# A change to a kernel

A Trainium2 kernel in raw Bass. Each change is traced through the code before it is run; then its result is given, and at the end why.

## The inputs

From the reference program:

~~~python
D_MODEL = 1024
BATCH = 1
SEQ = 512
DEPTH = 1
GRID_W = 64
CTX_LEN = 256
FF_HALF = 2816
F_GROUPS = 4
F_GROUP_DIM = 128
F_WIDTH = F_GROUPS * F_GROUP_DIM
M_HEADS = 4
M_HEAD_DIM = 256
M_WIDTH = M_HEADS * M_HEAD_DIM
CONV_K = 3
CHUNK = 128
N_ADA = 9
EPS = 1e-6
COL_F = 0
COL_Q = COL_F + F_WIDTH
COL_K = COL_Q + M_WIDTH
COL_V = COL_K + M_WIDTH
COL_O = COL_V + M_WIDTH
COL_GATES = COL_O + M_WIDTH
COL_BR = COL_GATES + 4 * M_HEADS
IN_WIDTH = COL_BR + 2 * D_MODEL
DN_HEADS = 8
DN_HEAD_DIM = 128
DN_DIM = DN_HEADS * DN_HEAD_DIM
DN_CHUNK = 64
CONV_WIDTH = 4
SGU_GROUPS = 8
SGU_GROUP_DIM = 128
SGU_DIM = SGU_GROUPS * SGU_GROUP_DIM
SGU_CHUNK = 128
N_GROUPS = 4
EXPERTS_PER_GROUP = 4
N_EXPERTS = N_GROUPS * EXPERTS_PER_GROUP
TOP_K_IN_GROUP = 2
EXPERT_FF = 256
DEEPNORM_ALPHA = (2.0 * DEPTH) ** 0.25
DEEPNORM_BETA = (8.0 * DEPTH) ** -0.25
LN_EPS = 1e-5
NORM_EPS = 1e-6
PROJ_SIZES = (3 * DN_DIM, DN_DIM, DN_HEADS, DN_HEADS, 2 * SGU_DIM, D_MODEL, D_MODEL)
def setup_inputs(seed=0):
    out = dict(first_inputs(seed))
    for name, value in second_inputs(seed + 1).items():
        if name != "x":
            out[name + "_2"] = value
    return out
def setup_inputs(seed=0):
    import zlib
    import numpy as np
    out = dict(_drawn_inputs(seed))
    spreads = {}
    factors = {'conv_b': 36.957,
     'head_g': 2.782,
     'sgu_ln_g_2': 5.486,
     'sgu_ln_b_2': 30.532,
     'router_group_b_2': 6.702,
     'router_expert_b_2': 29.398,
     'ln2_b_2': 2.851,
     'dn_norm_g_2': 2.803,
     'spatial_b_2': 2.76}
    for name, (base, spread) in spreads.items():
        noise = np.random.default_rng([zlib.crc32(name.encode()), seed]).standard_normal(out[name].shape)
        drawn = base * np.exp(spread * noise) if base else spread * noise
        out[name] = __import__('jax').numpy.asarray(drawn.astype(out[name].dtype))
    for name, factor in factors.items():
        out[name] = (out[name] * factor).astype(out[name].dtype)
    return out
~~~

## The kernel

This version passes the check below. Parts that the changes do not touch are left out, as marked.

~~~python
import contextlib
import numpy as np
import concourse.bass as bass
from concourse import mybir
F32 = mybir.dt.float32
F32R = mybir.dt.float32r
ALU = mybir.AluOpType
ACT = mybir.ActivationFunctionType
ds = bass.ds
P = 128
D = 1024
KT = D // P
T = 512
TC = 256
W = T + TC
# ... lines 16 to 40 left out
TMP = CONST + 4608
MAIN = TMP + 5 * W * 4 + 1024
# ... lines 43 to 59 left out
START = {}
_at = 0
for _n, _s, _f in STREAM:
    START[_n] = (_at, _at + _s)
# ... lines 64 to 68 left out
    def __init__(self, e, name):
        self.e, self.nc, self.name, self.used = e, e.nc, name, []
    def sem(self, name):
        s = self.nc.alloc_semaphore(f"{self.name}_{name}")
        self.used.append(s)
        return s
    def sb(self, name, shape, offset, dt=F32):
        size = int(np.prod(shape[1:])) * 4
        assert offset + size <= LIMIT, (self.name, name, offset + size - LIMIT)
        return self.nc.alloc_sbuf_tensor_at(f"{self.name}_{name}", shape, dt, offset=offset)
# ... lines 79 to 103 left out
    at = 0
# ... lines 105 to 122 left out
    sp, e.loaded_upto = (e.loaded_upto, min(upto + 2, NSLOTS)), max(e.loaded_upto, min(upto + 2, NSLOTS))
    return sp, pool
def feed_sp(e, sp, span):
    tiles = {n: f for n, _, f in STREAM}
    def load(name, i, p, g, ihalf, ghalf):
        sp.wait_ge(e.w_split, g - 1)
        src = e.dram[name]
        sp.dma_start(e.raw[p][:, 0:tiles[name] * P],
                     src[i] if isinstance(i, int) else src[ds(i, 1)].rearrange("a p n -> p (a n)")
                     ).then_inc(e.w_landed[p], 16)
    slots(sp, *span, load)
# ... lines 134 to 154 left out
def pe_feature_major(e, p, kt, ntile, xh, xl, ctx, between=None, ready=None, half=None):
    done = None
# ... lines 157 to 163 left out
        at = (n * kt + k) * P
        done = three_pass(e, e.bank[2 * p + n][:, :], e.whi[p][:, at:at + P], e.wlo[p][:, at:at + P],
                          xh[:, k, 0:T], xl[:, k, 0:T], k == 0, k == kt - 1)
# ... lines 167 to 176 left out
    done = None
    for t in range(NCH + (NCC if ctx else 0)):
        bank = e.bank[2 * p + t // 2] if t < NCH else e.bank[4 + p]
# ... lines 180 to 187 left out
def parts_of(w):
    return [(slice(0, T), 0)] + ([(slice(T, W), 1)] if w == W else [])
NSTRIP = 4
# ... lines 191 to 194 left out
    def __init__(self, e):
        self.e, self.st = e, Stage(e, "cond")
        self.SC = self.st.sb("sc", [P, KT, 32], MAIN + 141312)
        self.PS = self.st.sb("ps", [P, 2], MAIN + 142336)
        self.ring = [self.st.sb(f"ring{r}", [P, KT * SLOT], MAIN + r * 8192) for r in range(PER_STEP)]
        self.part = [self.st.sb(f"part{r}", [P, SLOT], TMP + 4 * W * 4 + r * SLOT * 4) for r in range(4)]
        self.landed = [self.st.sem(f"landed{r}") for r in range(PER_STEP)]
        self.used, self.parted, self.turned, self.mixed, self.chain = (
            self.st.sem(n) for n in ("used", "parted", "turned", "mixed", "chain"))
        self.steps = (ADA * D // SLOT - EARLY) // PER_STEP
        assert EARLY + PER_STEP * self.steps == ADA * D // SLOT
# ... lines 206 to 217 left out
        at = PARAM_AT["b_ada"] + 2 * n0
# ... lines 219 to 222 left out
        e, V = self.e, self.e.nc.vector
# ... lines 224 to 270 left out
class FirstNorm:
    def __init__(self, e, uh, ul):
        self.e, self.uh, self.ul = e, uh, ul
        e.cond = Conditioning(e)
        self.st = st = Stage(e, "n1")
# ... lines 276 to 326 left out
    def act(self, act):
# ... lines 328 to 354 left out
        for k in range(KT):
# ... lines 356 to 358 left out
            for c, s in parts_of(W):
                last = nc.scalar.activation(self.t[k % 4][:, c], self.x[:, k, c], ACT.Identity,
                                            scale=e.gs[:, 0, k, s:s + 1], bias=e.mods[:, k, s:s + 1])
# ... lines 362 to 369 left out
        V = nc.vector
# ... lines 371 to 406 left out
class RunningSum:
    def __init__(self, e, st, w, squares):
        self.e, self.squares = e, squares
        if squares:
            self.sq = [st.sb(f"run_sq{r}", [P, w], TMP + r * W * 4) for r in range(2)]
            self.squared = st.sem("run_squared")
        self.acc = st.sb("run_acc", [P, w], TMP + 4 * W * 4)
        self.summed = st.sem("run_summed")
# ... lines 415 to 428 left out
class NormFront:
    def __init__(self, e, name, w, y, uh, ul, seg, acc=None, post=None, pre=None, rstd=None, store=None):
        self.e, self.st, self.w, self.y, self.uh, self.ul = e, Stage(e, name), w, y, uh, ul
        self.acc, self.post, self.pre, self.store, self.rstd = acc, post, pre, store, rstd
        self.after = e.summed if e.block is not None else None
# ... lines 434 to 443 left out
        bank = self.e.bank[(4, 6)[n] + s]
# ... lines 445 to 502 left out
    def dve(self, dve):
        nc, e, y = self.e.nc, self.e, self.y
        def scale(k, gain, j, done, n):
# ... lines 506 to 539 left out
        if self.pre is not None:
            scale(0, e.gs, self.pre, self.normed, 1)
            for k in range(KT):
# ... lines 543 to 546 left out
                dve.wait_ge(self.hi_ready, k + 1)
# ... lines 548 to 557 left out
def strips(ap):
    return ap.rearrange("p (b c) -> p b c", c=NSTRIP * 64)
class NormSums:
    def __init__(self, e, name, w, y, x, j, temps_at, pick_at, banks, x_in):
        self.e, self.st, self.w, self.y, self.x, self.j, self.x_in = e, Stage(e, name), w, y, x, j, x_in
        self.acc = {q: self.st.sb(f"acc_{q}", [P, w], TMP + m * W * 4) for m, q in enumerate(SUMS)}
        self.tmp = {q: [self.st.sb(f"tmp_{q}{r}", [P, w], temps_at + (2 * m + r) * w * 4) for r in range(2)]
# ... lines 565 to 572 stand in the diff
    def out(self, q, j):
        return self.e.bank[self.banks[q]][32 * j:32 * j + 32, 0:self.w // NSTRIP]
    def act(self, act, k, written):
        nc, r = self.e.nc, k % 2
        if k == 0:
            act.wait_ge(*self.x_in)
# ... lines 579 to 590 stand in the diff
            dve.wait_ge(*self.x_in)
# ... lines 592 to 600 stand in the diff
        dve.wait_ge(self.x_squared, k + 1)
        dve.wait_ge(self.z_squared, k + 1)
        dve.wait_ge(self.crossed, k + 1)
        if k >= 2:
            dve.wait_ge(self.summed, k - 1)
# ... lines 606 to 608 left out
        last.then_inc(self.summed, 1)
    def pe(self, pe):
        nc, e = self.e.nc, self.e
        ready = {"xx": self.x_squared, "yy": self.y_squared, "zz": self.z_squared, "xz": self.crossed}
        pe.wait_ge(self.summed, KT - 2)
        for q in ("xx", "yy", "zz", "xz"):
            for j in range(NSTRIP):
                nc.tensor.matmul(self.out(q, j), e.mean_ones[:, 0:32], strips(self.acc[q][:, :])[:, :, 64 * j:64 * j + 64],
                                 start=True, stop=False)
        for q in ("xx", "yy", "zz", "xz"):
            pe.wait_ge(ready[q], KT)
            for j in range(NSTRIP):
                last = nc.tensor.matmul(self.out(q, j), e.mean_ones[:, 0:32],
# ... lines 622 to 715 stand in the diff
        if self.joint:
            for n in ("zz", "xz", "xx"):
                dve.wait_ge(self.sums.sum_ready[n], 1)
        link(V.tensor_tensor(self.a[:, :], bank["zz"], self.inv1[:, :], ALU.mult))
        link(V.scalar_tensor_tensor(self.b[:, :], bank["xz"], 2.0, self.a[:, :], ALU.mult, ALU.add))
        link(V.tensor_tensor(self.c[:, :], self.b[:, :], self.inv1[:, :], ALU.mult))
# ... lines 722 to 772 stand in the diff
    st = Stage(e, name)
    nc = e.nc
    hh = st.sb("hh", [P, htiles, w], hid_at, F32R)
# ... lines 776 to 778 left out
    silu_ready, hi_ready, lo_ready = (st.sem(n) for n in ("silu_ready", "hi_ready", "lo_ready"))
    running = RunningSum(e, st, w, True) if sums is None else None
    e.summed = (running.summed, KT + 1) if sums is None else None
    e.res_in = None
    ctx = w == W
    a, b = START[f"{up}0"][0], START[f"{down}1"][1]
    sp_span, pool_span = feed_ahead(e, b)
    with block_of(e) as block:
        @block.sync
        def _(sp):
# ... lines 789 to 791 left out
            if cond is not None:
                for i in range(1, cond.steps + 1):
                    feed_sp(e, sp, (fed, fed + 1))
                    if i == 1:
                        sp.wait_ge(front.normed, KT)
                    fed += 1
                    cond.sp(sp, i)
            if late_load is not None:
# ... lines 800 to 802 left out
                sp.wait_ge(e.slot_done, START[f"{up}1"][1])
                sp.dma_start(late_load[0][:, :, :], late_load[1]).then_inc(late_load[2], 16)
                sums.sp(sp)
            feed_sp(e, sp, (fed, sp_span[1]))
            if late_load is not None:
                sp.wait_ge(late_load[2], 16)
                sp.wait_ge(sums.pick_in, 16)
# ... lines 810 to 821 stand in the diff
                front.pe(pe)
            for half in range(2):
                def up_slot(nm, i, p, g, ih, gh, ready=None):
                    pe_slot_begin(e, pe, g)
                    pe_feature_major(e, p, KT, 2, uh, ul, ctx, ready=ready).then_inc(e.slot_done, 1)
                g0, g1 = START[f"{up}{half}"]
                if front is not None and half == 0:
                    slots(pe, g0, g0 + 1, lambda *s: up_slot(*s, ready=lambda k: pe.wait_ge(front.lo_ready, k + 1)))
# ... lines 830 to 926 left out
class Product:
    def __init__(self, seg, pe_body, act_body=None, dve_body=None, ready=None, act_start=None, dve_start=None,
                 sp_start=None, sp_end=None, stages=(), straight=False, pe_end=None):
        self.straight, self.pe_end = straight, pe_end
        self.seg, self.pe_body, self.act_body, self.dve_body, self.ready = seg, pe_body, act_body, dve_body, ready
        self.act_start, self.dve_start, self.sp_start, self.sp_end, self.stages = (
            act_start, dve_start, sp_start, sp_end, stages)
# ... lines 934 to 944 left out
        def body(nm, i, p, g, ih, gh, ready=None):
# ... lines 946 to 966 left out
def products(e, runs):
    sp_span, pool_span = feed_ahead(e, START[runs[-1].seg][1])
# ... lines 969 to 988 left out
        for st in r.stages:
            st.close()
def project_1(e, uh, ul, K, Q, V, XF, bias_tok, front, rows):
    st = Stage(e, "proj")
    nc = e.nc
    raw = [st.sb(f"raw{n}", [P, W], TMP + n * W * 4) for n in range(2)]
    con = [st.sb(f"con{n}", [P, W], TMP + (2 + n) * W * 4) for n in range(2)]
    bias_in, tap_done, silu_done, spilled = (st.sem(n) for n in ("bias_in", "tap_done", "silu_done", "spilled"))
    a, b = START["gates"][0], START["wxf"][1]
    GR = rows.GR
    conv_w, conv_b = PARAM_AT["conv_w"], PARAM_AT["conv_b"]
    def column(at, i, n):
        return e.params[:, at + 2 * i + n:at + 2 * i + n + 1] if isinstance(i, int) else \
            e.params[:, ds(at + n + 2 * i, 1)]
    sp_span, pool_span = feed_ahead(e, b)
# ... lines 1004 to 1020 stand in the diff
            front.pe(pe)
            def fm(ntile, ctx, ready=None):
                def body(nm, i, p, g, ih, gh):
                    pe_slot_begin(e, pe, g)
                    pe_feature_major(e, p, KT, ntile, uh, ul, ctx, ready=ready).then_inc(e.slot_done, 1)
                return body
            def tm(ctx):
                def body(nm, i, p, g, ih, gh):
                    pe_slot_begin(e, pe, g)
                    pe_token_major(e, p, 256, uh, ul, ctx).then_inc(e.slot_done, 1)
                return body
            def first_pair():
# ... lines 1033 to 1035 left out
                for k in range(KT):
                    pe.wait_ge(front.lo_ready, k + 1)
                    at = slice(k * P, (k + 1) * P)
                    for p in (g % 2, 1 - g % 2):
                        three_pass(e, e.bank[2 * p][:, :], e.whi[p][:, at], e.wlo[p][:, at], uh[:, k, 0:T], ul[:, k, 0:T],
                                   k == 0, k == KT - 1)
                        last = three_pass(e, e.bank[4 + p][:, 0:TC], e.whi[p][:, at], e.wlo[p][:, at], uh[:, k, T:W],
# ... lines 1043 to 1049 stand in the diff
                        at = slice((KT + k) * P, (KT + k + 1) * P)
                        last = three_pass(e, out, e.whi[p][:, at], e.wlo[p][:, at], uh[:, k, c], ul[:, k, c], k == 0,
                                          k == KT - 1)
                last.then_inc(e.slot_done, 1)
# ... lines 1054 to 1062 left out
        @block.scalar
        def _(act):
            g0 = START["gates"][0]
# ... lines 1066 to 1072 stand in the diff
            def features(dst, w, bias_at, conv_at, m0):
                def body(nm, i, p, g, ih, gh):
                    act.wait_ge(e.slot_done, g + 1)
                    for n in range(2):
                        last = nc.scalar.activation(raw[n][:, 0:T], e.bank[2 * p + n][:, :], ACT.Identity,
# ... lines 1078 to 1081 left out
                    last.then_inc(e.acc_free, 1)
# ... lines 1083 to 1159 left out
class Fourier:
    def __init__(self, e, XF, yh, yl, at, c_at, uh, ul):
        self.e, self.st, self.XF, self.yh, self.yl, self.uh, self.ul = e, Stage(e, "four"), XF, yh, yl, uh, ul
        sb = self.st.sb
        self.dft_t, self.dft_c = sb("dft_t", [P, 2, NCH, FH], at), sb("dft_c", [P, 3, P], c_at)
        self.AB = sb("ab", [P, 2, 4, FH], at + 16384)
        self.y = [sb(f"y{r}", [P, T], TMP + r * T * 4) for r in range(2)]
        self.const_in, self.ab_psum, self.ab_ready, self.y_psum, self.y_part, self.hi_ready, self.lo_ready, self.u_in = (
            self.st.sem(n) for n in ("const_in", "ab_psum", "ab_ready", "y_psum", "y_part", "hi_ready", "lo_ready",
                                     "u_in"))
        self.dft_in = [self.st.sem(f"dft_in{s}") for s in range(2)]
# ... lines 1171 to 1232 left out
class ScanRows:
    def __init__(self, e, GR, LF, B, RM, ZERO, MP, GC, AE):
        self.e, self.st = e, Stage(e, "rows")
        self.GR, self.LF, self.B, self.RM, self.ZERO, self.MP, self.GC, self.AE = GR, LF, B, RM, ZERO, MP, GC, AE
        self.pre_ready, self.abs_ready, self.exp_ready, self.ln_ready, self.rows_ready, self.col_psum, self.col_ready, \
            self.chain = (self.st.sem(n) for n in ("pre_ready", "abs_ready", "exp_ready", "ln_ready", "rows_ready",
                                                   "col_psum", "col_ready", "chain"))
        self.linked = 0
        self.cut = [[(slice(32 * d, 32 * d + MH), slice(c, c + P)) for c, _ in STEPS[d]] for d in range(2)]
# ... lines 1242 to 1260 left out
    def dve_sums(self, dve):
        nc, R, link = self.e.nc, 36, self.link
        GR, LF, B, RM, ZERO = self.GR, self.LF, self.B, self.RM, self.ZERO
# ... lines 1264 to 1295 left out
        for m, (rows, bank, at) in enumerate(((self.LF, 6, 0), (self.B, 6, n * R), (self.GR, 7, 0))):
# ... lines 1297 to 1308 left out
def scan(e, Q, K, V, C, S, HT, RM, LF, GC, AE, DEC, SEL, MASK, tnum_at, four):
    st = Stage(e, "scan")
# ... lines 1311 to 1315 left out
    lat = [j >= NCC for j, _ in groups]
# ... lines 1317 to 1320 left out
    again = [lat[g] and not fresh[g] for g in range(NG)]
# ... lines 1322 to 1326 left out
    sel_in, zeroed, dec_psum, dec_ready, turned, kept, bc_done, w1_done, wm_done, sw_done, kw_done, num_done, inter_done, aged, upd_done,         c_done, t_done, rd_done, h_first, h_scaled, h_again, chain = (
            st.sem(n) for n in ("sel_in", "zeroed", "dec_psum", "dec_ready", "turned", "kept", "bc_done", "w1_done",
                                "wm_done", "sw_done", "kw_done", "num_done", "inter_done", "aged", "upd_done", "c_done", "t_done", "rd_done",
                                "h_first", "h_scaled", "h_again", "chain"))
# ... lines 1331 to 1368 left out
            def spread(g):
                j, d, c, ch, end = where(g)
                if g >= 2:
                    pe.wait_ge(w1_done, g - 1)
                for h in range(MH):
                    last = nc.tensor.matmul(e.bank[g % 2][:, h * P:(h + 1) * P],
                                            SEL[32 * d:32 * d + MH, h * P:(h + 1) * P], RM[32 * d:32 * d + MH, c:c + P],
                                            start=True, stop=True)
                last.then_inc(bc_done, 1)
# ... lines 1378 to 1581 left out
    def __init__(self, e, name, x, heads, rstd, gain, gate, oh, ol, factor=None):
        self.e, self.st, self.heads, self.wide, self.factor = e, Stage(e, name), heads, D // heads, factor
        self.x, self.rstd, self.gain, self.gate, self.oh, self.ol = x, rstd, gain, gate, oh, ol
        self.stats = self.st.sb("stats", [P, NCH, heads, 6], TMP)
        self.mv = self.st.sb("mv", [P, NCH * heads, 2], TMP + 1024)
        self.ms, self.sd = (self.st.sb(n, [P, NCH * heads], TMP + 1280 + m * 128) for m, n in enumerate(("ms", "sd")))
        self.v = [self.st.sb(f"v{b}", [P, T], TMP + 1536 + b * T * 4) for b in range(2)]
        self.chain, self.ms_ready, self.sd_ready, self.scaled, self.turned, self.v_ready, self.hi_ready, self.lo_ready = (
            self.st.sem(n) for n in ("chain", "ms_ready", "sd_ready", "scaled", "turned", "v_ready", "hi_ready",
                                     "lo_ready"))
    def dve_norm(self, dve):
        nc, done = self.e.nc, [0]
# ... lines 1594 to 1660 left out
        return pe_feature_major(e, p, KT, 2, xh, xl, False, between=norm and (lambda: norm.pe(pe, i)), ready=ready)
# ... lines 1662 to 1678 left out
def product_gate(e, seg, kt, xh, xl, gate, ready=None):
# ... lines 1680 to 1689 left out
def product_gate_split(e, seg, xh, xl, gate, other, yh, yl, ready=None, pe_last=None, act_last=None):
    st = Stage(e, seg + "_s")
    nc = e.nc
    t_ready, v_ready, hi_ready = (st.sem(n) for n in ("t_ready", "v_ready", "hi_ready"))
# ... lines 1694 to 1720 left out
        return pe_feature_major(e, p, KT, 2, xh, xl, False, ready=ready)
# ... lines 1722 to 1747 left out
        return pe_feature_major(e, p, KT, 2, xh, xl, False, ready=ready)
# ... lines 1749 to 1752 left out
    st = Stage(e, seg)
# ... lines 1754 to 1783 left out
    def __init__(self, e, GR, R, SEL, COL, GL, at):
        self.e, self.st, self.GR, self.R, self.SEL, self.COL, self.GL = e, Stage(e, "drows"), GR, R, SEL, COL, GL
        self.x, self.t1, self.t2, self.zero = (self.st.sb(n, [DNH, T], at + m * T * 4)
                                               for m, n in enumerate(("x", "t1", "t2", "zero")))
        self.ea = self.st.sb("ea", [DNH, 1], at + 4 * T * 4)
        self.sel_in, self.x_ready, self.abs_ready, self.exp_ready, self.ln_ready, self.beta_ready, self.g_ready, \
            self.kd_pre, self.rows_ready, self.col_psum, self.col_ready, self.gl_ready, self.chain = (
                self.st.sem(n) for n in ("sel_in", "x_ready", "abs_ready", "exp_ready", "ln_ready", "beta_ready",
                                         "g_ready", "kd_pre", "rows_ready", "col_psum", "col_ready", "gl_ready",
                                         "chain"))
# ... lines 1794 to 1816 left out
        done = [0]
# ... lines 1818 to 1858 left out
    st = Stage(e, "proj2")
# ... lines 1860 to 1863 left out
    SS, R2, RR = (st.sb(n, [P, NCH, 2 * DNH], at + m * 256) for m, n in enumerate(("ss", "r2", "rr")))
    con_done, tap_done, silu_done, spilled, turned, kept, squared, r2_done, rr_done, chain = (
        st.sem(n) for n in ("con_done", "tap_done", "silu_done", "spilled", "turned", "kept", "squared", "r2_done",
                            "rr_done", "chain"))
# ... lines 1868 to 1873 left out
    sp_span, pool_span = feed_ahead(e, b)
# ... lines 1875 to 2402 left out
    st = Stage(e, "sguv")
# ... lines 2404 to 2408 left out
    ln_in, gelu_done, var_ready, std_ready, chain = (st.sem(n) for n in ("ln_in", "gelu_done", "var_ready", "std_ready",
                                                                        "chain"))
    a, b = START["wv2"]
    u_slots = START["wu2"]
    sp_span, pool_span = feed_ahead(e, u_slots[1])
# ... lines 2414 to 2480 left out
    def __init__(self, e, VT, UG, WS, SB, gh, gl):
        self.e, self.st = e, Stage(e, "spat")
        self.VT, self.UG, self.WS, self.SB, self.gh, self.gl = VT, UG, WS, SB, gh, gl
        self.wm = WS
        self.msk = self.st.sb("msk", [P, P], TMP + 12800)
        self.t = [self.st.sb(f"t{r}", [P, T], TMP + 4608 + r * T * 4) for r in range(2)]
        self.v = [self.st.sb(f"v{r}", [P, T], TMP + 4608 + (2 + r) * T * 4) for r in range(2)]
        self.ws_in, self.w_ready, self.mixed, self.t_ready, self.v_ready, self.hi_ready, self.lo_ready = (
            self.st.sem(n) for n in ("ws_in", "w_ready", "mixed", "t_ready", "v_ready", "hi_ready", "lo_ready"))
# ... lines 2490 to 2793 left out
    def pool(self, pool, xs, scattered):
        nc = self.e.nc
        pool.wait_ge(self.dest_ready, 1)
        pool.wait_ge(self.rec_ready, 1)
        for t in range(NCH):
            pool.wait_ge(self.late.row_ready, t + 1)
            nc.gpsimd.indirect_dma_start(out=xs, out_offset=bass.IndirectOffsetOnAxis(ap=self.dest[:, t:t + 1], axis=0),
                                         in_=self.tok[:, t, :], in_offset=None).then_inc(scattered, 16)
# ... lines 2802 to 2885 left out
def moe(e, lead, late):
# ... lines 2887 to 2927 left out
    with block_of(e) as block:
# ... lines 2929 to 3104 left out
        def _(dve):
# ... lines 3106 to 3119 left out
            def gate(x):
                b, j = x // EPG, x % EPG
                dve.wait_ge(silu_done, x + 1)
                dve.wait_ge(xb_in[b % 2], 16 * (b // 2) + 16)
                if x >= 2:
                    dve.wait_ge(pe_turn, x - 1)
                nc.vector.scalar_tensor_tensor(h[x % 2][:, :], sil[x % 2][:, :], XB[b % 2][:, D + j:D + j + 1],
                                               e.bank[x % 2][:, EFF:2 * EFF], ALU.mult, ALU.mult).then_inc(gate_done, 1)
# ... lines 3128 to 3218 left out
def layout_inputs(i):
# ... lines 3220 to 3243 left out
    pick = np.zeros((P, NSTRIP, P), np.float32)
# ... lines 3245 to 3304 left out
    sel = np.zeros((36, MH, P), np.float32)
# ... lines 3306 to 3318 left out
def setup(nc, dram):
# ... lines 3320 to 3327 left out
    def resident(n, shape):
        t = at(n, shape, off[0])
        off[0] += (int(np.prod(shape[1:])) * 4 + 31) // 32 * 32
        assert off[0] <= TMP, (n, off[0] - TMP)
        return t
# ... lines 3333 to 3339 stand in the diff
        nc.alloc_semaphore(n) for n in ("w_hi", "w_split", "slot_done", "acc_free"))
    return e
def program(nc, dram):
    e = setup(nc, dram)
    uh = nc.alloc_sbuf_tensor_at("uh_a", [P, KT, W], F32R, offset=MAIN + 24576)
    ul = nc.alloc_sbuf_tensor_at("ul_a", [P, KT, W], F32R, offset=MAIN + 49152)
# ... lines 3346 to 3348 left out
    with one_block(e):
        lat_in = Stage(e, "late_in")
        loaded = lat_in.sem("loaded")
        sums = NormSums(e, "s2", W, y, xr, 0, MAIN + 49152, TMP + 4 * W * 4, (6, 7, 1, 3), (loaded, 16))
        ffn(e, "fa", "gu_a", "dn_a", W, HTILES, uh, ul, y, MAIN + 73728, front=n1, late_load=(xr, dram["x"], loaded),
# ... lines 3354 to 3364 stand in the diff
        RM, ZERO = at("RM", [36, W], 17408), nc.alloc_sbuf_tensor_at("ZERO", [36, P], F32, offset=TMP + 5 * W * 4)
        GC, DEC, MP = at("GC", [P, (NCH + NCC) * 36], 140416), at("DEC", [P, 2, 24], 141280), at("MP", [36, 8], 141504)
        AE = at("AE", [P, 2 * (NCH + NCC) * 36], 11264)
        rows = ScanRows(e, GR, LF, B, RM, ZERO, MP, GC, AE)
        project_1(e, uh, ul, K, Q, V, XF, bias_tok, n2, rows)
    SEL, MASK = at("SEL", [36, MH * P], 8192), at("MASK", [P, 2 * P], 10240)
    C = [at(f"C{n}", [P, 2, DH + 1], 24576 + n * 2080) for n in range(2 * MH)]
    S, HT = at("S", [P, NCH, MH, P], 41216), at("HT", [P, NCH, D], 58368)
    uh, ul = at("uh_r", [P, KT, T], 24576, F32R), at("ul_r", [P, KT, T], 40960, F32R)
    yfh, yfl = at("yfh", [P, 4, T], 107520, F32R), at("yfl", [P, 4, T], 115712, F32R)
    four = Fourier(e, XF, yfh, yfl, MAIN + 74752, MAIN + 20480, uh, ul)
    with one_block(e):
# ... lines 3377 to 3386 left out
        res_in = back_in.sem("res_in")
        sums = NormSums(e, "s3", T, Y1, XR, 1, MAIN + 123904, TMP + 12288, (4, 5, 6, 7), (res_in, 16))
        out = product_out_sums(e, "w_out", yh, yl, Y1, res_in, XR, dram["h1"], START["w_four"][1], sums, mixed_ready)
        products(e, [product_act(e, "wo", uh, ul, O, ACT.Sigmoid, "bo", act_start=norm.act_norm, dve_start=norm.dve_norm,
                                 ready=lambda pe, k: pe.wait_ge(four.u_in, 32)),
                     product_act(e, "wgf", uh, ul, GF, ACT.Sigmoid, "bgf", norm=norm, norm_ready=START["wo"][1],
                                 straight=True),
                     product_act(e, "wgm", uh, ul, GM, ACT.Sigmoid, "bgm"),
# ... lines 3395 to 3402 stand in the diff
        xh, xl = at("xh", [P, KT, T], 0, F32R), at("xl", [P, KT, T], 16384, F32R)
        p3 = NormFront(e, "p3", T, Y2, xh, xl, "gates2", acc=acc, post=(2, Y1), store=dram["h1"])
        QF, KF = at("QF", [P, DNH, T], 32768), at("KF", [P, DNH, T], 49152)
        VT, KT_ = at("VTD", [P, NCH, DNH, P], 65536), at("KTD", [P, NCH, DNH, P], 81920)
# ... lines 3407 to 3409 left out
        COL, GL = at("COL", [P, NCH, 4, DNH], 125952), at("GL", [P, DNH, NCH], 126464)
# ... lines 3411 to 3414 left out
        back_in = [back.sem(f"in{k}") for k in range(4)]
        def reload(sp):
            for k in range(4):
                kk = slice(2 * k, 2 * k + 2)
                for t, src in ((xr, "uh_s"), (xrl, "ul_s")):
                    sp.dma_start(t[:, kk, :].bitcast(F32), dram[src][:, kk, :]).then_inc(back_in[k], 16)
# ... lines 3421 to 3429 left out
    with one_block(e):
# ... lines 3431 to 3439 left out
        VT, LNP = at("VT", [P, NCH, D], 114688), at("LNP", [P, 2 * D], 65536)
        UG = at("UG", [P, KT, T], 32768)
        WS, SB = at("WS", [P, D // P, P], 73728), at("SB", [P, D // P, P], 77824)
# ... lines 3443 to 3466 left out
~~~

## The check

Each version is built for the chip and then run in the instruction-level simulator with its race detector on. The run must end, and the outputs must be finite and agree with the reference within bounds. A version can fail by a data race, a semaphore race, a deadlock, NaN or inf, wrong values, a read of memory that it has not written, or a refusal by the build. The simulator fills memory that was never written with NaN and refuses most reads of bytes that still belong to an earlier tile.

## Change 1, to the kernel above

~~~diff
--- before.py
+++ after.py
@@ -565,8 +565,8 @@
                     for m, q in enumerate(SUMS)}
         self.pick = self.st.sb("pick", [P, NSTRIP * P], pick_at)
         self.banks = dict(zip(SUMS, banks))
-        self.pick_in, self.x_squared, self.y_squared, self.z_squared, self.crossed, self.summed = (
-            self.st.sem(n) for n in ("pick_in", "x_squared", "y_squared", "z_squared", "crossed", "summed"))
+        self.pick_in, self.x_squared, self.y_squared, self.gated, self.z_squared, self.crossed, self.summed = (
+            self.st.sem(n) for n in ("pick_in", "x_squared", "y_squared", "gated", "z_squared", "crossed", "summed"))
         self.sum_ready = {q: self.st.sem(f"sum_{q}") for q in SUMS}
     def sp(self, sp):
         sp.dma_start(self.pick[:, :], self.e.dram["pick"]).then_inc(self.pick_in, 16)
@@ -579,12 +579,25 @@
         if k >= 2:
             act.wait_ge(self.summed, max(1, k - 2))
         nc.scalar.activation(self.tmp["xx"][r][:, :], self.x[:, k, 0:self.w], ACT.Square).then_inc(self.x_squared, 1)
+        if k == KT - 1:
+            nc.scalar.activation(self.e.warm[:, :], self.e.eps[:, 0:1], ACT.Sqrt).then_inc(self.gated, 1)
         act.wait_ge(*written)
         nc.scalar.activation(self.tmp["yy"][r][:, :], self.y[:, k, 0:self.w], ACT.Square).then_inc(self.y_squared, 1)
+        if k == KT - 1:
+            for c, s in parts_of(self.w):
+                last = nc.scalar.activation(self.tmp["zz"][r][:, c], self.y[:, k, c], ACT.Square,
+                                            scale=self.e.gg[:, self.j, k, s:s + 1])
+            last.then_inc(self.z_squared, 1)
+            return
+        act.wait_ge(self.y_squared, k + 1)
+        self.gate(k).then_inc(self.gated, 1)
+        act.wait_ge(self.gated, k + 1)
+        nc.scalar.activation(self.tmp["zz"][r][:, :], self.y[:, k, 0:self.w], ACT.Square).then_inc(self.z_squared, 1)
+    def gate(self, k):
         for c, s in parts_of(self.w):
-            last = nc.scalar.activation(self.tmp["zz"][r][:, c], self.y[:, k, c], ACT.Square,
-                                        scale=self.e.gg[:, self.j, k, s:s + 1])
-        last.then_inc(self.z_squared, 1)
+            last = self.e.nc.scalar.activation(self.y[:, k, c], self.y[:, k, c], ACT.Copy,
+                                               scale=self.e.gg[:, self.j, k, s:s + 1])
+        return last
     def dve(self, dve, k, written):
         V, r = self.e.nc.vector, k % 2
         if k == 0:
@@ -592,9 +605,13 @@
         dve.wait_ge(*written)
         if k >= 2:
             dve.wait_ge(self.summed, max(1, k - 2))
-        for c, s in parts_of(self.w):
-            last = V.scalar_tensor_tensor(self.tmp["xz"][r][:, c], self.y[:, k, c], self.e.gg[:, self.j, k, s:s + 1],
-                                          self.x[:, k, c], ALU.mult, ALU.mult)
+        if k == KT - 1:
+            for c, s in parts_of(self.w):
+                last = V.scalar_tensor_tensor(self.tmp["xz"][r][:, c], self.y[:, k, c], self.e.gg[:, self.j, k, s:s + 1],
+                                              self.x[:, k, c], ALU.mult, ALU.mult)
+        else:
+            dve.wait_ge(self.gated, k + 1)
+            last = V.tensor_tensor(self.tmp["xz"][r][:, :], self.y[:, k, 0:self.w], self.x[:, k, 0:self.w], ALU.mult)
         last.then_inc(self.crossed, 1)
         if k == 0 or k == KT - 1:
             return
@@ -622,94 +639,93 @@
                                         strips(self.tmp[q][1][:, :])[:, :, 64 * j:64 * j + 64], start=False, stop=True)
             last.then_inc(self.sum_ready[q], 1)
 class JoinedNorm:
-    def __init__(self, e, name, sums, uh, ul, pre, ring_at, wide_at, r1_at, r12, r2, again=None, store=None, joint=True):
+    def __init__(self, e, name, sums, uh, ul, pre, g, ring_at, r1, r2, store=None, joint=True):
         self.e, self.st, self.sums, self.w, self.y, self.x = e, Stage(e, name), sums, sums.w, sums.y, sums.x
-        self.uh, self.ul, self.pre, self.again, self.store, self.joint = uh, ul, pre, again, store, joint
-        self.r12, self.r2 = r12, r2
+        self.uh, self.ul, self.pre, self.g, self.store, self.joint = uh, ul, pre, g, store, joint
+        self.r1, self.r2 = r1, r2
         w, sb, q = self.w, self.st.sb, self.w // NSTRIP
-        self.R2, self.R1 = sb("r2s", [P, w], TMP), sb("r1s", [P, w], r1_at)
+        self.R2, self.R1 = sb("r2s", [P, w], TMP), sb("r1s", [P, w], TMP + W * 4)
         self.sd1, self.inv1, self.a, self.b, self.c, self.d, self.sd2, self.inv2 = (
             sb(n, [P, q], TMP + 2 * W * 4 + m * W) for m, n in enumerate(
                 ("sd1", "inv1", "a", "b", "c", "d", "sd2", "inv2")))
-        self.inv12 = sb("inv12", [P, q], wide_at)
-        self.cg = sb("cg", [P, KT, 2], wide_at + W)
-        self.m, self.z, self.t, self.u = ([sb(f"{n}{r}", [P, w], ring_at + (2 * i + r) * w * 4) for r in range(2)]
-                                          for i, n in enumerate("mztu"))
-        (self.again_in, self.chain, self.sd1_ready, self.inv1_ready, self.mean_ready, self.sd2_ready, self.inv2_ready,
-         self.inv12_ready, self.r2_psum, self.r12_psum, self.r1_psum, self.r2_ready, self.r1_ready, self.m_ready,
-         self.z_ready, self.t_ready, self.u_ready, self.hi_ready, self.lo_ready, self.shared, self.added, self.stored
-         ) = (self.st.sem(n) for n in (
-             "again_in", "chain", "sd1_ready", "inv1_ready", "mean_ready", "sd2_ready", "inv2_ready", "inv12_ready",
-             "r2_psum", "r12_psum", "r1_psum", "r2_ready", "r1_ready", "m_ready", "z_ready", "t_ready", "u_ready",
-             "hi_ready", "lo_ready", "shared", "added", "stored"))
+        self.z, self.t, self.u = ([sb(f"{n}{r}", [P, w], ring_at + (2 * i + r) * w * 4) for r in range(2)]
+                                  for i, n in enumerate("ztu"))
+        (self.chain, self.sd1_ready, self.inv1_ready, self.mean_ready, self.sd2_ready, self.inv2_ready, self.r1_psum,
+         self.r2_psum, self.r1_ready, self.r2_ready, self.gated_last, self.z_ready, self.added, self.t_ready,
+         self.u_ready, self.hi_ready, self.lo_ready, self.stored) = (self.st.sem(n) for n in (
+             "chain", "sd1_ready", "inv1_ready", "mean_ready", "sd2_ready", "inv2_ready", "r1_psum", "r2_psum",
+             "r1_ready", "r2_ready", "gated_last", "z_ready", "added", "t_ready", "u_ready", "hi_ready", "lo_ready",
+             "stored"))
     def sp(self, sp):
-        if self.again is not None:
-            sp.wait_ge(self.e.slot_done, self.again[2])
-            sp.dma_start(self.again[0][:, :, :], self.again[1]).then_inc(self.again_in, 16)
         if self.store is not None:
-            sp.wait_ge(self.added, KT)
-            sp.dma_start(self.store, self.y[:, :, 0:T]).then_inc(self.stored, 16)
-            sp.wait_ge(self.stored, 16)
-    def spread(self, where, src, done):
-        lat, ctx = where
+            for k in range(KT):
+                sp.wait_ge(self.added, k + 1)
+                sp.dma_start(self.store[:, k, :], self.y[:, k, 0:T]).then_inc(self.stored, 16)
+    def packed(self, bank, j):
+        q = self.w // NSTRIP
+        at = j * q if len(bank) == 1 else j % 2 * q
+        return bank[j * len(bank) // NSTRIP][:, at:at + q]
+    def spread(self, bank, src, done):
         for j in range(NSTRIP):
-            sel = self.sums.pick[:, j * P:(j + 1) * P]
-            last = self.e.nc.tensor.matmul(strips(lat)[:, :, 64 * j:64 * j + 64], sel, src[:, 0:P], start=True, stop=True)
-            if self.w == W:
-                last = self.e.nc.tensor.matmul(ctx[:, 64 * j:64 * j + 64], sel, src[:, P:P + 64], start=True, stop=True)
+            last = self.e.nc.tensor.matmul(self.packed(bank, j), self.sums.pick[:, j * P:(j + 1) * P], src[:, :],
+                                           start=True, stop=True)
         last.then_inc(done, 1)
     def pe(self, pe):
         if self.joint:
             pe.wait_ge(self.sums.pick_in, 16)
+        pe.wait_ge(self.e.acc_free, self.g)
+        pe.wait_ge(self.inv1_ready, 1)
+        self.spread(self.r1, self.inv1, self.r1_psum)
         pe.wait_ge(self.inv2_ready, 1)
         self.spread(self.r2, self.inv2, self.r2_psum)
-        pe.wait_ge(self.inv12_ready, 1)
-        self.spread(self.r12, self.inv12, self.r12_psum)
+        pe.wait_ge(self.r1_ready, 1)
         pe.wait_ge(self.r2_ready, 1)
-        self.spread(self.r2, self.inv1, self.r1_psum)
-    def copy_out(self, dst, done):
-        for c, s in parts_of(self.w):
-            last = self.e.nc.scalar.activation(dst[:, c], self.r2[s], ACT.Copy)
+    def unpack(self, act, dst, bank, ready, done):
+        q, n = self.w // NSTRIP, NSTRIP // len(bank)
+        act.wait_ge(ready, 1)
+        for m, b in enumerate(bank):
+            out = dst[:, :].rearrange("p (b s c) -> p s b c", s=NSTRIP, c=64)[:, m * n:(m + 1) * n]
+            src = b[:, 0:n * q].rearrange("p (s b c) -> p s b c", s=n, c=64)
+            last = self.e.nc.scalar.activation(out, src, ACT.Copy)
         last.then_inc(done, 1)
     def act(self, act):
         nc, e, q = self.e.nc, self.e, self.w // NSTRIP
+        p = (self.g + 1) % 2
         if self.joint:
             act.wait_ge(self.sums.sum_ready["yy"], 1)
         nc.scalar.activation(self.sd1[:, :], e.bank[self.sums.banks["yy"]][:, 0:q], ACT.Sqrt, bias=e.eps[:, 0:1]
                              ).then_inc(self.sd1_ready, 1)
+        act.wait_ge(e.w_landed[p], 16 * ((self.g + 1) // 2) + 16)
+        act.wait_ge(e.slot_done, self.g)
+        nc.scalar.activation(e.whi[p][:, :], e.raw[p][:, :], ACT.Copy).then_inc(e.w_hi, 1)
         act.wait_ge(self.mean_ready, 1)
         nc.scalar.activation(self.sd2[:, :], self.d[:, :], ACT.Sqrt, bias=e.eps[:, 0:1]).then_inc(self.sd2_ready, 1)
-        act.wait_ge(self.r2_psum, 1)
-        self.copy_out(self.R2, self.r2_ready)
+        self.unpack(act, self.R1, self.r1, self.r1_psum, self.r1_ready)
+        if self.joint:
+            act.wait_ge(self.sums.y_squared, KT)
+            act.wait_ge(self.sums.z_squared, KT)
+            act.wait_ge(self.sums.crossed, KT)
+        self.sums.gate(KT - 1).then_inc(self.gated_last, 1)
+        self.unpack(act, self.R2, self.r2, self.r2_psum, self.r2_ready)
         for k in range(KT):
             act.wait_ge(self.t_ready, k + 1)
             if k >= 2:
                 act.wait_ge(self.lo_ready, k - 1)
             for c, s in parts_of(self.w):
                 last = nc.scalar.activation(self.u[k % 2][:, c], self.t[k % 2][:, c], ACT.Identity,
+                                            scale=e.gs[:, self.pre, k, s:s + 1],
                                             bias=e.mods[:, 3 * self.pre * KT + k, s:s + 1])
             last.then_inc(self.u_ready, 1)
             act.wait_ge(self.u_ready, k + 1)
             nc.scalar.activation(self.uh[:, k, :], self.u[k % 2][:, :], ACT.Copy).then_inc(self.hi_ready, 1)
-            if k == 1:
-                act.wait_ge(self.r1_psum, 1)
-                self.copy_out(self.R1, self.r1_ready)
-    def pool(self, pool):
-        pool.wait_ge(self.r2_ready, 1)
-        for k in range(KT):
-            if k >= 2:
-                pool.wait_ge(self.t_ready, k - 1)
-            self.e.nc.gpsimd.tensor_tensor(self.m[k % 2][:, :], self.x[:, k, 0:self.w], self.R2[:, :], ALU.mult
-                                           ).then_inc(self.m_ready, 1)
     def dve(self, dve):
         e, V, q, done = self.e, self.e.nc.vector, self.w // NSTRIP, [0]
         bank = {n: e.bank[b][:, 0:q] for n, b in self.sums.banks.items()}
+        p = (self.g + 1) % 2
         def link(ins):
             done[0] += 1
             ins.then_inc(self.chain, 1)
             dve.wait_ge(self.chain, done[0])
-        V.tensor_tensor(self.cg[:, :, :], e.gg[:, self.sums.j, :, :], e.gs[:, self.pre, :, :], ALU.mult
-                        ).then_inc(self.shared, 1)
         dve.wait_ge(self.sd1_ready, 1)
         V.reciprocal(self.inv1[:, :], self.sd1[:, :]).then_inc(self.inv1_ready, 1)
         dve.wait_ge(self.inv1_ready, 1)
@@ -722,51 +738,35 @@
         V.tensor_tensor(self.d[:, :], bank["xx"], self.c[:, :], ALU.add).then_inc(self.mean_ready, 1)
         dve.wait_ge(self.sd2_ready, 1)
         V.reciprocal(self.inv2[:, :], self.sd2[:, :]).then_inc(self.inv2_ready, 1)
-        dve.wait_ge(self.inv2_ready, 1)
-        V.tensor_tensor(self.inv12[:, :], self.inv1[:, :], self.inv2[:, :], ALU.mult).then_inc(self.inv12_ready, 1)
-        dve.wait_ge(self.shared, 1)
-        dve.wait_ge(self.r12_psum, 1)
+        dve.wait_ge(e.w_hi, self.g + 2)
+        V.tensor_tensor(e.wlo[p][:, :], e.raw[p][:, :], e.whi[p][:, :].bitcast(F32), ALU.subtract).then_inc(e.w_split, 1)
         def z(k):
-            for c, s in parts_of(self.w):
-                last = V.scalar_tensor_tensor(self.z[k % 2][:, c], self.y[:, k, c], self.cg[:, k, s:s + 1], self.r12[s],
-                                              ALU.mult, ALU.mult)
-            last.then_inc(self.z_ready, 1)
+            if k >= 2:
+                dve.wait_ge(self.added, k - 1)
+            if k == KT - 1:
+                dve.wait_ge(self.gated_last, 1)
+            V.tensor_tensor(self.z[k % 2][:, :], self.y[:, k, 0:self.w], self.R1[:, :], ALU.mult).then_inc(self.z_ready, 1)
         def lo(k):
             dve.wait_ge(self.hi_ready, k + 1)
             V.tensor_tensor(self.ul[:, k, :], self.u[k % 2][:, :], self.uh[:, k, :].bitcast(F32), ALU.subtract
                             ).then_inc(self.lo_ready, 1)
+        dve.wait_ge(self.r1_ready, 1)
         z(0)
         for k in range(KT):
+            dve.wait_ge(self.z_ready, k + 1)
+            V.tensor_tensor(self.y[:, k, 0:self.w], self.z[k % 2][:, :], self.x[:, k, 0:self.w], ALU.add
+                            ).then_inc(self.added, 1)
             if k + 1 < KT:
-                if k:
-                    dve.wait_ge(self.t_ready, k)
                 z(k + 1)
-            dve.wait_ge(self.z_ready, k + 1)
-            dve.wait_ge(self.m_ready, k + 1)
+            dve.wait_ge(self.added, k + 1)
+            if k == 0:
+                dve.wait_ge(self.r2_ready, 1)
             if k >= 2:
                 dve.wait_ge(self.u_ready, k - 1)
-            for c, s in parts_of(self.w):
-                last = V.scalar_tensor_tensor(self.t[k % 2][:, c], self.m[k % 2][:, c], e.gs[:, self.pre, k, s:s + 1],
-                                              self.z[k % 2][:, c], ALU.mult, ALU.add)
-            last.then_inc(self.t_ready, 1)
+            V.tensor_tensor(self.t[k % 2][:, :], self.y[:, k, 0:self.w], self.R2[:, :], ALU.mult).then_inc(self.t_ready, 1)
             if k:
                 lo(k - 1)
         lo(KT - 1)
-        dve.wait_ge(self.t_ready, KT)
-        dve.wait_ge(self.r1_ready, 1)
-        if self.again is not None:
-            dve.wait_ge(self.again_in, 16)
-        x = self.x if self.again is None else self.again[0]
-        for k in range(KT + 1):
-            if k < KT:
-                if k >= 2:
-                    dve.wait_ge(self.added, k - 1)
-                V.scalar_tensor_tensor(self.z[k % 2][:, 0:T], self.y[:, k, 0:T], e.gg[:, self.sums.j, k, 0:1],
-                                       self.R1[:, 0:T], ALU.mult, ALU.mult).then_inc(self.z_ready, 1)
-            if k:
-                dve.wait_ge(self.z_ready, KT + k)
-                V.tensor_tensor(self.y[:, k - 1, 0:T], self.z[(k - 1) % 2][:, 0:T], x[:, k - 1, 0:T], ALU.add
-                                ).then_inc(self.added, 1)
 def tile_at(t, i):
     return t[:, i, :] if isinstance(i, int) else t[:, ds(i, 1), :].rearrange("p a w -> p (a w)")
 def ffn(e, name, up, down, w, htiles, uh, ul, y, hid_at, front=None, late_load=None, cond=None, sums=None):
@@ -810,12 +810,7 @@
         @block.gpsimd
         def _(pool):
             pool.wait_ge(e.w_split, 2)
-            if front is not None and cond is None:
-                feed_pool(e, pool, (pool_span[0], pool_span[0] + 1))
-                front.pool(pool)
-                feed_pool(e, pool, (pool_span[0] + 1, pool_span[1]))
-            else:
-                feed_pool(e, pool, pool_span)
+            feed_pool(e, pool, (pool_span[0] + (front is not None and cond is None), pool_span[1]))
         @block.tensor
         def _(pe):
             if front is not None:
@@ -1004,17 +999,17 @@
     with block_of(e) as block:
         @block.sync
         def _(sp):
+            feed_sp(e, sp, (sp_span[0], sp_span[0] + 1))
             front.sp(sp)
             sp.wait_ge(front.lo_ready, KT)
-            sp.dma_start(bias_tok[:, :], e.dram["bias_tok"]).then_inc(bias_in, 16)
             sp.dma_start(e.dram["uh_s"], uh[:, :, 0:T].bitcast(F32)).then_inc(spilled, 16)
             sp.dma_start(e.dram["ul_s"], ul[:, :, 0:T].bitcast(F32)).then_inc(spilled, 16)
-            feed_sp(e, sp, sp_span)
+            sp.wait_ge(front.stored, 16 * KT)
+            sp.dma_start(bias_tok[:, :], e.dram["bias_tok"]).then_inc(bias_in, 16)
+            feed_sp(e, sp, (sp_span[0] + 1, sp_span[1]))
             sp.wait_ge(spilled, 32)
         @block.gpsimd
         def _(pool):
-            feed_pool(e, pool, (pool_span[0], pool_span[0] + 1))
-            front.pool(pool)
             feed_pool(e, pool, (pool_span[0] + 1, pool_span[1]))
         @block.tensor
         def _(pe):
@@ -1043,7 +1038,6 @@
                                           ul[:, k, T:W], k == 0, k == KT - 1)
                         if k == KT - 1 and p == g % 2:
                             last.then_inc(e.slot_done, 1)
-                pe.wait_ge(front.r1_ready, 1)
                 p = 1 - g % 2
                 for out, c in ((e.bank[2 * p + 1][:, :], slice(0, T)), (e.bank[4 + p][:, TC:2 * TC], slice(T, W))):
                     for k in range(KT):
@@ -1066,7 +1060,7 @@
             at = PARAM_AT["bgate"]
             front.act(act)
             act.wait_ge(e.slot_done, g0 + 1)
-            act.wait_ge(front.stored, 16)
+            act.wait_ge(front.stored, 16 * KT)
             nc.scalar.activation(GR[:, 0:T], e.bank[2 * (g0 % 2)][:, :], ACT.Identity, bias=e.params[:, at:at + 1])
             nc.scalar.activation(GR[:, T:W], e.bank[4 + g0 % 2][:, 0:TC], ACT.Identity,
                                  bias=e.params[:, at:at + 1]).then_inc(e.acc_free, 1)
@@ -3333,7 +3327,7 @@
     e.params, e.mods = resident("params", [P, NPARAM]), resident("mods", [P, ADA * KT, 2])
     e.gs, e.gg = resident("gs", [P, 3, KT, 2]), resident("gg", [P, 3, KT, 2])
     e.ident, e.ones, e.mean_ones = (resident(n, [P, P]) for n in ("ident", "ones", "mean_ones"))
-    e.one_col, e.eps = resident("one_col", [P, 1]), resident("eps", [P, 2])
+    e.one_col, e.eps, e.warm = resident("one_col", [P, 1]), resident("eps", [P, 2]), resident("warm", [P, 1])
     e.bank = [nc.alloc_psum_tensor(f"bank{b}", [P, 512], F32) for b in range(8)]
     e.w_landed = [nc.alloc_semaphore(f"w_landed{p}") for p in range(2)]
     e.w_hi, e.w_split, e.slot_done, e.acc_free = (
@@ -3354,11 +3348,8 @@
             cond=e.cond, sums=sums)
         at = lambda n, shape, off, dt=F32: nc.alloc_sbuf_tensor_at(n, shape, dt, offset=MAIN + off)
         uh, ul = at("uh_m", [P, KT, W], 24576, F32R), at("ul_m", [P, KT, W], 49152, F32R)
-        free = 2 * (START["gates"][0] % 2) + 1
-        n2 = JoinedNorm(e, "n2", sums, uh, ul, 1, MAIN + 74752, TMP + 14336, TMP + W * 4, (e.bank[6][:, :], e.bank[7][:, 0:TC]),
-                        (e.bank[free][:, :], e.bank[4 - free][:, 0:TC]),
-                        again=(at("x_again", [P, KT, T], 124032), dram["x"][:, :, 0:T], START["gates"][0]),
-                        store=dram["h1"])
+        n2 = JoinedNorm(e, "n2", sums, uh, ul, 1, START["gates"][0], MAIN + 74752, (e.bank[0], e.bank[2]),
+                        (e.bank[4], e.bank[5]), store=dram["h1"])
         K, V, Q = at("K", [P, KT, W], 74752), at("V", [P, NCH + NCC, D + MH], 99328), at("Q", [P, KT, T], 124032)
         XF, bias_tok, GR = at("XF", [P, NCH, 512], 0), at("bias_tok", [P, D + 512], 8192), at("GR", [P, W], 14336)
         B, LF = at("B", [36, W], 20480), nc.alloc_sbuf_tensor_at("LF", [36, W], F32, offset=TMP + 4 * W * 4)
@@ -3395,8 +3386,7 @@
                      product_gate(e, "w_four", 4, yfh, yfl, GF), mixed, out])
         back_in.close()
     uh, ul = at("uh_b", [P, KT, T], 0, F32R), at("ul_b", [P, KT, T], 16384, F32R)
-    n3 = JoinedNorm(e, "n3", sums, uh, ul, 2, MAIN + 123904, TMP + 14336, TMP + 4 * W * 4, (e.bank[4][:, :], None), (e.bank[5][:, :], None),
-                    joint=False)
+    n3 = JoinedNorm(e, "n3", sums, uh, ul, 2, START["gu_b0"][0], MAIN + 123904, (e.bank[0],), (e.bank[1],), joint=False)
     Y2 = at("Y2", [P, KT, T], 107520)
     with one_block(e):
         acc = ffn(e, "fb", "gu_b", "dn_b", T, HTILES, uh, ul, Y2, MAIN + 32768, front=n3)
~~~

### Trace

1. The diff, hunk by hunk.
   - `NormSums.__init__`: new semaphore `gated`.
   - `NormSums.act`: a warm `Sqrt` into `e.warm` at k=7. For k<7, `gate(k)` scales `y[:, k]` in place, then squares it into `tmp["zz"]`.
   - `NormSums.dve`: `xz` becomes a plain product behind `gated` for k<7.
   - `JoinedNorm`: `m`, `cg`, `inv12`, `again` and the pool body go. R1 sits at TMP+3072. z, t and u form a six-buffer ring. r1 and r2 use banks (0,2)/(4,5) for n2 and 0/1 for n3.
   - `JoinedNorm.act` and `.dve` now also split weight slot g+1 (`whi`, `w_hi`; `wlo`, `w_split`).
   - `ffn` and `project_1`: Pool skips its first slot; SP is reordered; `stored` counts 16*KT.
   - `setup`: resident `warm`. `program`: new constructor arguments.

2. Is `y[:, k]` overwritten under a reader? For k=0, ACT squares y into `yy`, then `act.wait_ge(self.y_squared, 1)` precedes the gate. DVE's product has `dve.wait_ge(self.gated, k + 1)`. At k=7 the warm-up brings `gated` to 8, but no printed wait asks for 8; both engines use raw y with `gg` there. `x_squared`, `y_squared`, `z_squared` and `crossed` all still reach 8, which the PE waits need.

3. The deferred `sums.gate(KT - 1)` follows waits on `y_squared`, `z_squared` and `crossed` at KT. `z(7)` waits `gated_last`. No reader of y[7] is left open.

4. Do the tmp rings hold? k=2 reuses k=0's buffers behind `summed >= 1`; k=7 reuses k=5's behind `summed >= 5`, the sum made at k=5. ACT at k waits for an older sum than DVE at k produces, so no cycle forms.

5. Packing for W=768: q=192, bytes per bank 2*192*4=1536 of 2048. j=0,1 go to the first bank at 0 and 192, j=2,3 to the second. `unpack` reads (s=2,b=3,c=64) and writes column b*256+s*64+c, the inverse of `strips`. For T: q=128, 4*128=512 columns fill one bank exactly. The second `start=True` clears only bits, not data, as the Trainium skill's PSUM page states, and each group is one matmul.

6. Bank collisions: the sums of n2 lie in 6, 7, 1, 3; r1 in 0, 2; r2 in 4, 5. `pe.wait_ge(self.e.acc_free, self.g)` covers evacuation of every earlier slot, and the waits on `r1_ready` and `r2_ready` replace the removed `pe.wait_ge(front.r1_ready, 1)` ahead of the product. For n3, the sums are in 4 to 7 and the spreads in 0 and 1.

7. R1 moved for n3 to TMP+3072..5119, clear of R2 (TMP..2047) and of sd1 at TMP+6144. Its last reader is `z(7)`, before `lo_ready` reaches 8. The ring needs 6*3072=18432 bytes in n2, less than the old 24576.

8. Output loop: z(0), add, z(1), t(0); then at k=2 `z` is guarded by `added >= 1` and t by `u_ready >= 1`. At k=7, `z(7)` has `added >= 6` and `gated_last`. `x[:, k]` is read by the add before `t_ready`, hence before `uh[:, k]` is written, so even a per-k overlay is ordered, where `again` once reloaded x. Where xr lies is left out. The value is ((y·gg·r1)+x)·r2·gs+bias, unchanged algebraically.

9. Stores: eight DMAs share `stored`, but every wait asks for 128, the full sum. `bias_tok` and GR follow that wait.

10. `warm` adds 32 resident bytes under `assert off[0] <= TMP`; NPARAM is left out, so the sum cannot be formed.

11. Split of slot g+1. ACT waits `w_landed[p]` at 16*((g+1)//2)+16, the right per-parity count, and `slot_done >= g`, so slot g-1 is finished with `whi[p]`. DVE waits `w_hi >= g + 2`. SP's later load of slot g+3 waits `w_split >= g+2`. The data of this slot are ordered.

12. Are increments of `w_hi` and `w_split` ordered between engines? Pool now skips one slot, which must be g+1 for the counts to agree; then slot g is split by Pool in the preceding ffn. The body of `feed_pool` is left out. After the change, Pool's slot g+2 follows `slot_done` for slot g, which needs `lo_ready`, later on DVE than the new `w_split`. That direction is closed, if Pool waits to reuse `whi`.

13. The other direction: does anything place Pool's split of slot g before ACT's `w_hi` for g+1? Slot g+1's load waits only `w_split >= g`, from `sp.wait_ge(e.w_split, g - 1)` with index g+1, meaning slots up to g-1. `slot_done >= g` also needs slots up to g-1 only. `sum_ready` adds nothing about slot g. No printed wait in this path asks for slot g's split.

14. So in n2 (joint, with no visible barrier between ffn and project_1), DVE's `w_hi >= g + 2` proves Pool's high part of slot g, but not its low part. DVE may then raise `w_split` to g+1 while Pool's own increment for slot g is still due. SP's load of slot g+2 waits exactly `w_split >= g+1`. Either increment meets it, and under the wrong one the DMA rewrites `raw[g % 2]` while Pool still reads it. Likewise, a Pool wait on `w_hi >= g+1` could be met by ACT.

15. Is that ambiguity handled as elsewhere? At the start, `pool.wait_ge(e.w_split, 2)` makes Pool wait for the first two splits before it adds its own. No matching wait guards the new hand-over from Pool to ACT and DVE. In n3, `joint=False` begins another `one_block`, so a boundary probably orders it.

16. Ranking: arithmetic, banks, shapes and data waits close. The open place is the shared weight counters in n2, found by ordering rather than by likely timing. The left-out feed code leaves doubt, but the forecast is a semaphore race on `w_split` or `w_hi`, ahead of any resulting data race on `raw`.

Verdict before the run: it fails with a semaphore race (chance of passing: 38 in 100).

### Result

The version failed with a semaphore race.

~~~text
SemaphoreRace: Activation (I-4988) increments semaphore 102:w_hi from 39 to 40 and is not ordered after Pool (I-478)'s wait for it >= 39, which can be met by Pool (I-476) (incremented it to 39) and also by this update: on hardware the wait may pass after either.
~~~

## Trying a fix

Step 14 found this, with g = 38: Pool (I-478) waits for `w_hi` >= 39, and Activation (I-4988) raises it from 39 to 40 for slot g+1. The repair must order Activation's increment after Pool's finished split of slot g, shown by `w_split` >= 39.

~~~diff
--- before.py
+++ after.py
@@ -696,4 +696,5 @@
         nc.scalar.activation(self.sd1[:, :], e.bank[self.sums.banks["yy"]][:, 0:q], ACT.Sqrt, bias=e.eps[:, 0:1]
                              ).then_inc(self.sd1_ready, 1)
+        act.wait_ge(e.w_split, self.g + 1)
         act.wait_ge(e.w_landed[p], 16 * ((self.g + 1) // 2) + 16)
         act.wait_ge(e.slot_done, self.g)
~~~

Pool's `w_split` increment for slot g follows its `w_hi` wait, so Activation now follows both. DVE's `w_split` increment follows Activation through `w_hi`, which also closes the ambiguity at SP's next load. Pool's split of slot g likely needs nothing from this norm, so a deadlock is unlikely. The remaining risk is a later fault that the first one hid, in the left-out feed code, the n3 hand-over or the new memory layout. Chance of passing: 75 in 100.

The patched version passed the check.

The run confirms the order on the simulator; the patched version was not run on a chip. The patch cures the fault and keeps the change. It gives up one overlap: Activation's high copy for slot g+1, and the `sd2` work queued behind it, now follow Pool's whole split of slot g. The try asks more than the reported counter needs: an Activation wait for `w_hi` >= 39 would order its increment after those that Pool's wait counts. The wait on `w_split` also closes the second ambiguity, which that smaller wait would leave; the smaller wait was not run. That Pool raises `w_split` after its `w_hi` wait is assumed, as the feed body is left out. `n3` was not tested alone.

## Why change 1 failed

The rule comes from the message and the settled reading of a wait for at least a count: on these counters, raised by 1 each time, an increment that the wait did not count must be ordered after that wait, or after the increments that it counted. Before the change, `feed_pool(e, pool, (pool_span[0], pool_span[0] + 1))` kept slot g+1's split on Pool's own queue.

On a chip the counter is equally ambiguous. Whether the early wait alone spoils `wlo` is unclear, as Pool's feed body is left out. The paired ambiguity on `w_split` could let SP refill `raw` under Pool's read; not run.

The trace in hindsight. Steps 13 and 14 decided it, and they hold: the ACT path waits for nothing of slot g's split. Step 14 put `w_split` first; the message names `w_hi`, which that step's last sentence gives.

The patched version does not have the `w_split` ambiguity either: DVE waits `w_hi >= g + 2`, which needs ACT's increment, now after `w_split` has reached g+1.

Step 12 rested on the left-out `feed_pool`; the message agrees with its reading that Pool keeps slot g and skips g+1. Step 15 guessed at the `n3` boundary, which this result does not settle; the added line sits in the shared class and also runs there.

To carry over. When one turn of a counted hand-off moves from one engine to another, check that the new engine's increment is ordered after each earlier wait on that counter that does not count it, or after the increments that such a wait counts, not only that the turn's own buffers are free.
